# A change to a kernel

A Trainium2 kernel in raw Bass. Each change is traced through the code before it is run; then its result is given, and at the end why.

## The inputs

From the reference program:

~~~python
D_MODEL = 1024
BATCH = 1
SEQ = 256
DEPTH = 1
DEC_BATCH = 8
DEC_SEQ = 16
PAST_LEN = 512
CHUNK = 64
DK_A = 128
DV_A = 128
H_A = (D_MODEL // 2) // DV_A
QK_A = H_A * DK_A
V_A = H_A * DV_A
QKV_A = 2 * QK_A + V_A
CONV_W = 4
N_B = 64
H_B = (D_MODEL // 2) // N_B
D_B = H_B * N_B
W_LORA = 64
A_LORA = 64
G_LORA = 128
SHIFT_W = 3 * D_B + W_LORA + A_LORA + G_LORA
OFF_ALPHA = QKV_A
OFF_BETA = OFF_ALPHA + H_A
OFF_Z = OFF_BETA + H_A
OFF_RWKV = OFF_Z + V_A
OFF_MERGE = OFF_RWKV + SHIFT_W
IN_W = OFF_MERGE + 2 * D_MODEL
N_EXPERTS = 64
TOP_K = 8
N_GROUPS = 8
TOPK_GROUPS = 4
D_EXPERT = 256
D_SHARED = 256
ROUTED_SCALE = 2.5
DN_ALPHA = (2 * DEPTH) ** 0.25
DN_BETA = (8 * DEPTH) ** -0.25
LN_EPS = 1e-5
GN_EPS = 64e-5
RMS_EPS = 1e-6
kernel_name = 'hybrid_gdn_rwkv7_moe_stream_step'
~~~

The reference program's inputs, by name, type and shape:

~~~text
x_prompt: float32 [1, 256, 1024]
x_sample: float32 [8, 16, 1024]
c_prompt: float32 [1, 1024]
c_sample: float32 [8, 1024]
state_gdn_conv: float32 [1, 8, 3, 1536]
state_gdn: float32 [1, 8, 4, 128, 128]
state_rwkv_shift: float32 [1, 8, 1, 1792]
state_rwkv: float32 [1, 8, 8, 64, 64]
w_ada: float32 [1, 1024, 6144]
b_ada: float32 [1, 6144]
w_in: float32 [1, 1024, 5896]
conv_w: float32 [1, 4, 1536]
a_log: float32 [1, 4]
dt_bias: float32 [1, 4]
gdn_norm_w: float32 [1, 128]
mu_shift: float32 [1, 1792]
w0: float32 [1, 512]
w2: float32 [1, 64, 512]
a0: float32 [1, 512]
a2: float32 [1, 64, 512]
g2: float32 [1, 128, 512]
k_k: float32 [1, 512]
k_a: float32 [1, 512]
r_k: float32 [1, 8, 64]
lnx_g: float32 [1, 512]
lnx_b: float32 [1, 512]
p_a: float32 [1, 512, 1024]
p_b: float32 [1, 512, 1024]
w_o: float32 [1, 1024, 1024]
ln1_g: float32 [1, 1024]
ln1_b: float32 [1, 1024]
router_w: float32 [1, 1024, 64]
router_bias: float32 [1, 64]
we_gate: float32 [1, 64, 1024, 256]
we_up: float32 [1, 64, 1024, 256]
we_down: float32 [1, 64, 256, 1024]
ws_gate: float32 [1, 1024, 256]
ws_up: float32 [1, 1024, 256]
ws_down: float32 [1, 256, 1024]
ln2_g: float32 [1, 1024]
ln2_b: float32 [1, 1024]
~~~

## The kernel

This version passes the check below. Parts that the changes do not touch are left out, as marked.

~~~python
import concourse.bass as bass
from concourse import mybir
from contextlib import ExitStack
F32 = mybir.dt.float32
I32 = mybir.dt.int32
ALU = mybir.AluOpType
ACT = mybir.ActivationFunctionType
AX = mybir.AxisListType
P = 128
D = 1024
KC = D // P
SEQ = 256
NSEQ, LS = 8, 16
TILES = 3
T = TILES * P
HA = 4
HB, NB = 8, 64
PAIRS = HB // 2
DB = HB * NB
QKV = 3 * HA * P
QB = QKV // P
SHIFT_W = 3 * DB + 64 + 64 + 128
RB = SHIFT_W // P
OFF_ALPHA = QKV
OFF_Z = QKV + 2 * HA
OFF_RWKV = OFF_Z + HA * P
OFF_MERGE = OFF_RWKV + SHIFT_W
# ... lines 28 to 31 left out
LN_EPS, GN_EPS, RMS_EPS, L2_EPS = 1e-5, 64e-5, 1e-6, 1e-6
EXP_NEG_HALF = 0.6065306597126334
QW = 3 + SEQ + NSEQ * (LS + 3)
# ... lines 35 to 38 left out
RING = 3
# ... lines 40 to 44 left out
N_SOLO = 16
SOLO, PAIR = P, 64
# ... lines 47 to 52 stand in the diff
    out = [(r,) for r in range(N_FIX)]
    for i, pair in enumerate(pairs):
# ... lines 55 to 67 left out
def hybrid_kernel(nc, x_prompt, x_sample, c_prompt, c_sample, state_gdn_conv, state_gdn,
# ... lines 69 to 74 left out
    with ctx:
# ... lines 76 to 78 left out
        def S(name):
            if name not in sems:
                sems[name] = ctx.enter_context(nc.semaphore(name))
            return sems[name]
# ... lines 83 to 85 left out
            def do(self, ins, name=None, hold=True):
                name = name or self.own
                self.n[name] = self.n.get(name, 0) + 1
                ins.then_inc(S(name), 1)
                if hold:
                    self.eng.wait_ge(S(name), self.n[name])
        def flat(t, n, off=0):
            names = "abcd"[:len(t.shape) - 1]
            ap = t[tuple([slice(None)] * len(t.shape))]
            if len(names) > 1:
                ap = ap.rearrange(f"p {' '.join(names)} -> p ({' '.join(names)})")
            return ap[:, off:off + n]
        ident = sb("ident", [P, P])
        ones = sb("ones", [P, P])
        blk64 = sb("blk64", [P, P])
# ... lines 101 to 103 left out
        seq_rows = sb("seq_rows", [P, NSEQ])
# ... lines 105 to 107 left out
        a_neg = sb("a_neg", [P, HA])
        dtb = sb("dtb", [P, HA])
        gnw = sb("gnw", [P, P])
        lnx = sb("lnx", [P, 2, DB])
# ... lines 112 to 118 stand in the diff
        qkv = qr[:, 0:QB * QW].rearrange("p (b t) -> p b t", b=QB)
        rwp = qr[:, QB * QW:].rearrange("p (b t) -> p b t", b=RB)
        zs = sb("zs", [P, TILES, DB])
        gate = sb("gate", [P, TILES, DB])
        ring = sb("ring", [P, RING, KC, 512])
# ... lines 124 to 130 left out
        F1, F3 = F13[:, 0], F13[:, 1]
# ... lines 132 to 134 left out
        e_seq = sb("e_seq", [P, PAIRS, NSEQ])
# ... lines 136 to 139 left out
        inv = sb("inv", [P, 4, 3, 512])
        xs = sb("xs", [P, TILES, D])
# ... lines 142 to 145 left out
        eg = sb("eg", [P, 40])
        neg_eg = sb("neg_eg", [P, HA])
        stat = sb("stat", [P, 3, 16])
# ... lines 149 to 170 left out
        XT, YW = [flat(inv, 1536, 3072 + 1536 * i).rearrange("p (g x) -> p g x", g=3) for i in range(2)]
# ... lines 172 to 174 left out
        sq = flat(inv, 2 * PAIRS * T, 2 * PAIRS * T).rearrange("p (b t) -> p b t", b=8)
        w2a2 = flat(MT, DB, 2560)
        g2_sb = flat(MT, DB, 3072)
        rs_tmp = flat(MT, 2 * T, 1792).rearrange("p (a t) -> p a t", a=2)
# ... lines 179 to 189 stand in the diff
        last_out = flat(inv, 512, 4608)
        yT = flat(inv, 2 * PAIRS * T).rearrange("p (w b t) -> p w b t", w=2, b=4)
        ga_rows = flat(inv, 2048, 3072)[0:9, :]
        sg = flat(ring, 16 * T).rearrange("p (b t) -> p b t", b=16)
        mg_w = [flat(ring, 2048, 16 * T + 2048 * i).rearrange("p (k n) -> p k n", k=KC) for i in range(3)]
# ... lines 195 to 239 left out
        bank = [ctx.enter_context(nc.psum_tensor(f"bank{i}", [P, 512], F32)) for i in range(8)]
# ... lines 241 to 245 left out
        for key, banks in MG_STEPS.items():
            MG_STEPS[key] = [(mg_n + i, bk) for i, bk in enumerate(banks)]
            mg_n += len(banks)
# ... lines 249 to 256 stand in the diff
            return slice(t * P, (t + 1) * P)
        def col(c):
            return par[:, c:c + 1]
        w_in_v = w_in[0].rearrange("(k p) n -> p k n", p=P)
# ... lines 261 to 266 left out
        RING_SEQ = [("ada", i) for i in range(N_ADA1)]
# ... lines 268 to 270 left out
        def ring_use(n):
            kind, i = RING_SEQ[n]
# ... lines 273 to 277 left out
        NP_Z, NP_QKV, NP_MG, NP_END = RB, RB + 3, RB + QB + 3, RB + QB + 3 + 16
# ... lines 279 to 297 left out
        def _(pool):
            st = Steps(pool, "pool_chain")
            def fill(ap, value):
                st.do(pool.memset(ap, value))
            def where(ap, pattern, base, cm, op=ALU.is_ge, other=0.0):
                st.do(pool.affine_select(out=ap, in_=ap, compare_op=op, fill=other, base=base,
                                         pattern=pattern, channel_multiplier=cm))
# ... lines 305 to 344 left out
            fill(masks[:, :, :, :], 1.0)
            for kind in range(2):
                where(masks[:, kind, 0, :], [[1, P]], 0, -1, ALU.is_gt)
                where(masks[:, kind, 1, :], [[1, P]], 0, -1)
# ... lines 349 to 368 stand in the diff
                            channel_multiplier=0, allow_small_or_imprecise_dtypes=True))
# ... lines 370 to 425 left out
        def _(sp_):
            def load(dst, src, name):
                sp_.dma_start(dst, src).then_inc(S(name), 16)
            load(c_sb[0:1, :], c_prompt, "c_in")
            load(c_sb[1:9, :], c_sample, "c_in")
            def ring_load(n):
# ... lines 432 to 434 left out
                kind, i = RING_SEQ[n]
# ... lines 436 to 446 left out
            for n in range(RING, len(RING_SEQ)):
# ... lines 448 to 454 stand in the diff
                         state_rwkv[0, s, h:HB:2].rearrange("b v k -> v b k"), "rwkv_in")
            for w in range(4):
# ... lines 457 to 463 left out
                else:
                    for b in range(RB):
                        sp_.dma_start(shift_p[0, 0, :, tok(b)], last_out[9 * b:9 * b + 1, tok(w)]).then_inc(S("out"), 16)
# ... lines 467 to 485 stand in the diff
            load(pab[0], p_a[0].rearrange("(k p) n -> p k n", p=P), "ring0")
# ... lines 487 to 493 stand in the diff
                              ).then_inc(S("out"), 16)
            n_out += 48
            sp_.wait_ge(S("proj_mm"), NP_END)
# ... lines 497 to 526 left out
            def load_out(n):
                slot = (n + 1) % N_SLOT
                if n >= N_SLOT:
                    sp_.wait_ge(S("r_dn_mm"), TASK_OF[n - N_SLOT] + 1)
# ... lines 531 to 537 stand in the diff
            sp_.wait_ge(S("x_turned"), 18)
# ... lines 539 to 568 left out
            for t in range(TILES):
# ... lines 570 to 575 stand in the diff
            st = Steps(act, "act_chain")
            def load(dst, src, name):
                act.dma_start(dst, src).then_inc(S(name), 16)
            def f(out, in_, func, name=None, hold=True, **kw):
                st.do(act.activation(out, in_, func, **kw), name, hold)
# ... lines 581 to 583 left out
            def root(ap, k):
                act.wait_ge(S("var_in"), k)
                f(ap, ap, ACT.Sqrt, "var_root", hold=False)
# ... lines 587 to 598 left out
            def mod_rows(n):
# ... lines 600 to 602 left out
                for j in range(4):
                    rows = slice(32 * j, 32 * j + 9)
# ... lines 605 to 613 left out
            def projected(n):
                act.wait_ge(S("proj_mm"), n + 1)
# ... lines 616 to 623 left out
            def merge_gates(steps):
                for b, bk in steps:
                    act.wait_ge(S("proj_mm"), NP_MG + b + 1)
# ... lines 627 to 646 left out
            for t in range(3):
                act.wait_ge(S("proj_mm"), NP_Z + t + 1)
# ... lines 649 to 678 left out
            for i in range(8):
                act.wait_ge(S("z_turned"), i + 1)
                f(flat(ring, 512, 4096 + 512 * i), bank[4 + i % 4][:, :], ACT.Copy, "z_ev", hold=False)
            for q, t in enumerate(ORDER):
                act.wait_ge(S("gc"), q + 1)
                f(eg[:, :], gc[:, :], ACT.Exp, "decay_exp", hold=False)
# ... lines 685 to 695 stand in the diff
                        half = slice(64 * a, 64 * a + 64)
                        f(XT[half, g].rearrange("p (h i) -> p h i", h=4)[:, :, half],
                          XTp[half, g].rearrange("p (h i) -> p h i", h=4), ACT.Copy, "xt_full", hold=False)
# ... lines 699 to 724 stand in the diff
                f(ga_rows[:, 512 * i:512 * i + 512], bank[[4, 5, 6, 4][i]][0:9, :], ACT.Copy, "ga_r", hold=False)
            act.wait_ge(S("merged"), 8)
            for i, (kind, j) in enumerate(GA_STEPS):
# ... lines 728 to 767 left out
            def out_half(j):
# ... lines 769 to 771 left out
                act.activation(obuf[j % 2][:, 0:512], bank[4][:, :], ACT.Copy).then_inc(S("r_oA"), 1)
            for j in range(N_TASK):
# ... lines 774 to 780 left out
                act.activation(actT[:, j % 2, :], gu_bank(j)[:, 0:2 * P], ACT.Copy).then_inc(S("r_actT"), 1)
            out_half(N_TASK - 1)
            act.wait_ge(S("route"), R_MOST)
            with act.If(act.value_load(most[0:1, 0:1], min_val=0, max_val=T) > PAIR):
                def left(r, first, g):
# ... lines 786 to 791 left out
                    act.activation(actT[:, 0, :], bank[2][:, 0:2 * P], ACT.Copy).then_inc(S("r_actT"), 1)
                    act.wait_ge(S("r_dn_mm"), g + 1 + N_TASK)
                    act.activation(obuf[0][:, 0:512], bank[4][:, :], ACT.Copy).then_inc(S("r_oA"), 1)
# ... lines 795 to 798 left out
        def _(dve):
            st = Steps(dve, "dve_chain")
            V = nc.vector
            def tt(out, a, b, op, name=None, hold=True):
                st.do(V.tensor_tensor(out, a, b, op), name, hold)
            def ts(out, a, s1, s2, op0, op1=None, name=None, hold=True):
                if op1 is None:
                    st.do(V.tensor_scalar(out, a, s1, None, op0), name, hold)
                else:
                    st.do(V.tensor_scalar(out, a, s1, s2, op0, op1), name, hold)
# ... lines 809 to 814 left out
            def over(ap, n):
                return ap.unsqueeze(2).broadcast_to([P, ap.shape[1], n])
            def inv_root(ap, scale, eps, k):
                ts(ap, ap, scale, eps, ALU.mult, ALU.add, "var_in")
                dve.wait_ge(S("var_root"), k)
                st.do(V.reciprocal(ap, ap))
# ... lines 821 to 839 left out
            def modulate(before, shift, scale, banks, tiles=range(TILES)):
                for i in range(6):
# ... lines 842 to 845 left out
                    src = bank[banks[i]][:, :].rearrange("p (k t) -> p k t", k=4)
# ... lines 847 to 850 left out
                    else:
                        src, out = [v.rearrange("p k (s t) -> p k s t", s=NSEQ) for v in (src, out)]
# ... lines 853 to 937 left out
            for b in range(8):
                dve.wait_ge(S("len_all"), PAIRS + b + 1)
                stt(qkv[:, b, 0:T], qkv[:, b, 0:T], P ** -0.5 if b < 4 else 1.0, bank[b % 4][:, 0:T],
                    ALU.mult, ALU.mult, "len_used")
            dve.wait_ge(S("sp_ln"), 1)
            ts(sp_tmp[:, 0], sp_tmp[:, 0], 0.0, None, ALU.max)
# ... lines 944 to 949 stand in the diff
                dve.wait_ge(S("g_mm"), q + 1)
# ... lines 951 to 956 left out
                dve.wait_ge(S("decay_exp"), 2 * q + 2)
                dve.wait_ge(S("decay_exp"), 2 * q + 1)
# ... lines 959 to 967 left out
                for h in range(HB):
                    dve.wait_ge(S("rw_mm"), HB * q + h + 1)
# ... lines 970 to 975 left out
                for l in range(LEVELS[q]):
# ... lines 977 to 984 left out
                    for g in range(3):
# ... lines 986 to 998 left out
                        if l < LEVELS[q] - 1:
                            xe = level_half(Xp[:, g], l, 0)
# ... lines 1001 to 1014 stand in the diff
                tt(Ot.rearrange(four, h=4), bank[1][:, :].rearrange(four, h=4), over(eg[:, 0:4], P), ALU.mult)
# ... lines 1016 to 1023 left out
                if t < 2:
                    for h in range(4):
# ... lines 1026 to 1068 stand in the diff
                    dve.wait_ge(S("out"), 16 * 52)
                cp(Y, bank[4][:, :])
                if t < 2:
                    tt(Zb[:, :].rearrange(four, h=4), bank[5][:, :].rearrange(four, h=4),
                       blk64[:, :].unsqueeze(1).broadcast_to([P, 4, P]), ALU.mult)
                    tt(Zb[:, :], Zb[:, :], Zp, ALU.add)
                    tt(Zb[:, :].rearrange(four, h=4), Zb[:, :].rearrange(four, h=4), over(e_tot[:, :, t], P),
# ... lines 1076 to 1099 stand in the diff
                rsum(mu8, Yh)
                ts(mu8, mu8, 1.0 / NB, None, ALU.mult)
                tt(Yh, Yh, over(mu8, NB), ALU.subtract)
# ... lines 1103 to 1111 left out
                tt(gate[:, t, :], gate[:, t, :], Y, ALU.mult, "branch_done")
            for i in range(6):
# ... lines 1114 to 1120 stand in the diff
                dve.wait_ge(S("pb_mm"), c + 1)
                tt(mtmp[:, 1], bank[2 + c % 2][:, 0:T], sg[:, 8 + c, :], ALU.mult)
                tt(merged[:, c, :], mtmp[:, 0], mtmp[:, 1], ALU.add, "merged")
            def layernorm(t, src_banks, which, name, rest=None):
                kind = int(t == 2)
                for j in range(2):
                    half = slice(512 * j, 512 * j + 512)
                    src = src_banks[j]
                    if rest is not None:
                        tt(lt[:, half], src, rest[:, half], ALU.add, "y_used" if j else None)
                        src = lt[:, half]
# ... lines 1132 to 1138 left out
                rows = (ln1_rows, ln2_rows)[which]
# ... lines 1140 to 1231 left out
            def out_half(j):
# ... lines 1233 to 1235 left out
                V.tensor_copy(obuf[j % 2][:, 512:1024], bank[5][:, :]).then_inc(S("r_oD"), 1)
# ... lines 1237 to 1262 left out
            with dve.If(dve.value_load(most[0:1, 0:1], min_val=0, max_val=T) > PAIR):
                def left(r, first, g):
# ... lines 1265 to 1281 left out
                    V.tensor_copy(obuf[0][:, 512:1024], bank[5][:, :]).then_inc(S("r_oD"), 1)
# ... lines 1283 to 1293 left out
        def _(pe):
            st = Steps(pe, "pe_chain")
            mm, tr = nc.tensor.matmul, nc.tensor.transpose
            def sig(ins, name):
                st.do(ins, name, hold=False)
# ... lines 1299 to 1314 left out
            def ring_wait(n):
                u = n % RING
                ring_n[u] += 1
                pe.wait_ge(S(f"ring{u}"), 16 * ring_n[u])
# ... lines 1319 to 1325 left out
            def turn_modulation(n):
                pe.wait_ge(S("ada_row"), n + 1)
                if 6 <= n < 10:
                    half = slice(64 * (n % 2), 64 * (n % 2) + 64)
# ... lines 1330 to 1386 left out
            for b in range(PAIRS):
                for w in range(2):
# ... lines 1389 to 1392 left out
                    half = slice(64 * w, 64 * w + 64)
# ... lines 1394 to 1416 left out
            pe.wait_ge(S("len_used"), PAIRS)
# ... lines 1418 to 1436 left out
            for b in range(8):
                if b >= 4:
                    pe.wait_ge(S("len_used"), PAIRS + b - 3)
                sig(mm(bank[b % 4][:, 0:T], ident[0:8, b:b + 1].broadcast_to([8, P]), len_rows,
                       start=True, stop=True), "len_all")
            pe.wait_ge(S("len_used"), PAIRS + 8)
            pe.wait_ge(S("last_q"), QB)
            for w in range(4):
                if w < 3:
                    src = last_q[:, 4 * w:4 * w + 4, :, :].rearrange("p b s w -> p (b s w)")
                else:
                    src = last_r[:, :, :].rearrange("p b s -> p (b s)")
                sig(tr(bank[w][0:src.shape[1], 0:P], src, ident[:, :]), "last_t")
            pe.wait_ge(S("rwkv_in"), 16 * 16)
            pe.wait_ge(S("proj_ev"), NP_MG)
            for i in range(8):
                if i >= 4:
                    pe.wait_ge(S("z_ev"), i - 3)
# ... lines 1455 to 1457 left out
            pe.wait_ge(S("z_ev"), 8)
            pe.wait_ge(S("last_ev"), 4)
            pe.wait_ge(S("gdn_in"), 16)
            pe.wait_ge(S("F_ready"), 1)
            mg_done = [0]
            def merge_gates(steps):
                for b, bk in steps:
                    i = b // 2
                    if b % 2 == 0:
                        pe.wait_ge(S(f"ring{i % 3}"), 16 * (RING_BASE[i % 3] + i // 3 + 1))
# ... lines 1468 to 1477 left out
            for q, t in enumerate(ORDER):
# ... lines 1479 to 1484 stand in the diff
                v_ = [qkv[:, 8 + h, tok(t)] for h in range(4)]
                pe.wait_ge(S("gb"), q + 1)
                for h in range(4):
                    mm(bank[6][:, tok(h)], gb[:, tok(h)], masks[:, kind, 1, :], start=True, stop=True)
# ... lines 1489 to 1503 left out
                for b in range(PAIRS):
                    if b >= 2:
                        pe.wait_ge(S("rw_mat"), HB * q + 2 * b - 2)
                    for i in range(4):
                        for j in range(2):
                            half = slice(64 * j, 64 * j + 64)
# ... lines 1510 to 1515 left out
                halves = [slice(0, 64), slice(64, 128)]
# ... lines 1517 to 1520 left out
                for l in range(min(LEVELS[q], 6)):
                    for g in range(3):
# ... lines 1523 to 1525 left out
                        elif g:
                            pe.wait_ge(S("rw_mat"), HB * q + 4 * g)
# ... lines 1528 to 1569 left out
                if t < 2:
                    for h in range(4):
                        mm(bank[0][:, tok(h)], k_[h], Sg[:, tok(h)], start=True, stop=True)
# ... lines 1573 to 1584 stand in the diff
                for h in range(4):
                    last = tr(bank[3][:, tok(h)], k_[h], ident[:, :])
# ... lines 1587 to 1592 left out
                pe.wait_ge(S("vn"), q + 1)
                if t < 2:
                    for h in range(4):
                        mm(bank[6][:, tok(h)], Kd[:, tok(h)], vn[:, tok(h)], start=True, stop=True)
# ... lines 1597 to 1619 stand in the diff
                    return slice(NB * h, NB * h + NB)
# ... lines 1621 to 1651 stand in the diff
                    for h in (2 * b, 2 * b + 1):
                        hc = head_cols(h)
                        mm(bank[4][:, hc], MT[:, h, P:2 * P], sp[:, hc], start=(t == 2), stop=False)
                        last = mm(bank[4][:, hc], MT[:, h, 3 * P:4 * P], vt[:, hc], start=False,
                                  stop=(t == 2 or h % 2 == 1))
# ... lines 1657 to 1680 stand in the diff
                last = tr(bank[0][:, tok(b)], Zb[:, tok(b)], ident[:, :])
            sig(last, "z_turned")
            for i in range(6):
                if i >= 3:
                    pe.wait_ge(S("yT"), i - 2)
                src = (zs if i < 3 else gate)[:, i % 3, :]
# ... lines 1687 to 1693 stand in the diff
                sig(last, "ga_t")
# ... lines 1695 to 1715 left out
            def spread(i):
                kind, j = GA_STEPS[i]
# ... lines 1718 to 1934 left out
~~~

## The check

Each version is built for the chip and then run in the instruction-level simulator with its race detector on. The run must end, and the outputs must be finite and agree with the reference within bounds. A version can fail by a data race, a semaphore race, a deadlock, NaN or inf, wrong values, a read of memory that it has not written, or a refusal by the build. The simulator fills memory that was never written with NaN and refuses most reads of bytes that still belong to an earlier tile. The race detector takes semaphore waits and drains, with what follows from them, as order. Queue order serves between TensorE's matmuls and transposes, except in the row-tile case below; on another engine it does not order a compute instruction's write after an earlier compute instruction's read, whatever the distance. It also counts as data races, when nothing orders them, two engines on one PSUM bank and 32-partition quadrant, reads included; two matmuls from different row tiles of one tiling mode into one bank and quadrant; and two Pool instructions in which different Q7 cores both read or both write the same 16 partitions, the cores being counted from each operand's start partition. A wait on an engine's compute instruction covers its earlier compute instructions. Most reads of SBUF or PSUM bytes last written under another tensor's name are refused, padding included.

## Change 1, to the kernel above

~~~diff
--- before.py
+++ after.py
@@ -47,6 +47,7 @@
 KEY_FIX = 25000
 R_TOK, R_CHOSEN, R_GATES, R_PERM, R_PICKED, R_IDS, R_ROWS, R_MOST = range(1, 9)
 M_SCORE, M_COUNT, M_PERM, M_POS = range(1, 5)
+PREP_ZRAW, PREP_XT, PREP_FR, PREP_F, PREP_S, PREP_Z = 1, 2, 4, 6, 6, 14
 def expert_tasks():
     pairs = [(r, r + 1) for r in range(N_SOLO, NE, 2)]
     solos = [(r,) for r in range(N_FIX, N_SOLO)]
@@ -112,7 +113,9 @@
         w_ab = sb("w_ab", [P, KC, 2 * HA])
         hx = sb("hx", [P, 4096])
         hT = hx[:, 0:KC * T].rearrange("p (k t) -> p k t", k=KC)
-        seq_cols = hx[:, KC * T:4096].rearrange("p (s c) -> p s c", s=NSEQ)
+        col_par = hx[:, KC * T:KC * T + 2 * P].rearrange("p (a c) -> p a c", a=2)
+        sp = hx[:, KC * T + 2 * P:KC * T + 2 * P + 512]
+        row_par = hx[:, KC * T + 768:KC * T + 770]
         cT = sb("cT", [P, KC, 9])
         modT = sb("modT", [P, 48, 9])
         qr = sb("qr", [P, QB * QW + RB * RW])
@@ -179,11 +182,16 @@
         DT = flat(xs, 512)
         Vt, R, vn, Kd, Ot = [flat(xs, 512, 512 * i) for i in range(1, 6)]
         gb = Ot
-        vt, F3t, F4t, Zp, W1n, sp = [flat(xs, 512, 512 * i) for i in range(6)]
+        vt, F3t, F4t, Zp, W1n = [flat(xs, 512, 512 * i) for i in range(5)]
         Ss = flat(ring, 4096).rearrange("p (s h v) -> p s h v", s=NSEQ, h=HA)
         Zs = flat(ring, 4096, 4096).rearrange("p (s b v) -> p s b v", s=NSEQ, b=PAIRS)
         Zraw = flat(ring, 4096, 8192).rearrange("p (s b v) -> p s b v", s=NSEQ, b=PAIRS)
-        sm = flat(ring, 4096, 8192).rearrange("p (a w s c) -> p a w s c", a=2, w=2, s=NSEQ)
+        kqm = flat(ring, 2048, 8192).rearrange("p (b a c) -> p b a c", b=8, a=2)
+        frm = flat(ring, 2048, 10240).rearrange("p (b a c) -> p b a c", b=8, a=2)
+        vnm = flat(ring, 1024, 8192).rearrange("p (a c) -> p a c", a=2)
+        spm = vnm
+        vtm = flat(ring, 1024, 9216).rearrange("p (a c) -> p a c", a=2)
+        zst = flat(ring, 2048, 10240).rearrange("p (s b k) -> p s b k", s=NSEQ, b=PAIRS)
         zout = flat(MT, 512)
         head_rows = NT[0:8, :]
         len_rows = flat(MT, T, 1792 + T)[0:8, :]
@@ -249,8 +257,11 @@
         GA_STEPS = [(kind, j) for kind in range(2) for j in range(2)]
         def level_half(ap, l, odd):
             return ap.rearrange("p (b two x) -> p b two x", two=2, x=1 << l)[:, :, odd, :]
-        def upd_bank(h, j):
-            return (6 if h % 2 == 0 else 2) + j
+        RT_BANK = [[7, 0, 1], [0, 2, 3]]
+        def kind_of(t):
+            return int(t == 2)
+        UPD_BANK, ZST_BANK = [1, 4, 6, 7], [1, 5, 6, 7]
+        ROW32 = [slice(32 * j, 32 * j + 32) for j in range(4)]
         def seqs(ap, n=LS):
             return ap.rearrange("p (s t) -> p s t", s=NSEQ)
         def tok(t):
@@ -349,20 +360,45 @@
             diagonal(masks[:, 1, :, :].rearrange("p a (b c) -> p a b c", b=NSEQ), [[0, 2]], NSEQ, LS)
             fill(same_seq[:, :], 1.0)
             diagonal(same_seq[:, :].rearrange("p (b c) -> p b c", b=NSEQ), [], NSEQ, LS)
-            fill(seq_cols[:, :, :], 1.0)
-            where(seq_cols[:, :, :], [[-LS, NSEQ], [1, P]], 0, 0)
-            where(seq_cols[:, :, :], [[LS, NSEQ], [-1, P]], LS - 1, 0)
+            fill(col_par, 0.0)
+            by_par = col_par.rearrange("p a (j w x) -> p a j w x", w=2, x=LS)
+            for a in range(2):
+                fill(by_par[:, a, :, a, :], 1.0)
             fill(seq_rows[:, :], 1.0)
             where(seq_rows[:, :], [[-LS, NSEQ]], 0, 1)
             where(seq_rows[:, :], [[LS, NSEQ]], LS - 1, -1)
+            st.do(pool.tensor_tensor(row_par, seq_rows[:, 0:2], seq_rows[:, 2:4], ALU.add))
+            for i in (4, 6):
+                st.do(pool.tensor_tensor(row_par, row_par, seq_rows[:, i:i + 2], ALU.add))
             fill(Sg[:, :], 0.0)
             fill(Zb[:, :], 0.0)
             n_const[0] = st.n["pool_chain"]
             pool.wait_ge(S("proj_mm"), NP_MG)
             pool.wait_ge(S("ab_mm"), 1)
-            st.do(pool.memset(flat(ring, 4096, 8192), 0.0), "zraw_clear")
+            st.do(pool.memset(flat(ring, 4096, 8192), 0.0), "seq_prep")
             pool.wait_ge(S("len_mm"), 2)
-            st.do(pool.memset(XT, 0.0), "xt_clear")
+            st.do(pool.memset(XT, 0.0), "seq_prep")
+            pool.wait_ge(S("z_turned"), 8)
+            pool.wait_ge(S("F_ready"), 1)
+            for w, src in enumerate((F1, rwp[:, 0:4, :])):
+                st.do(pool.tensor_tensor(frm[:, 4 * w:4 * w + 4],
+                                         src[:, :, tok(2)].unsqueeze(2).broadcast_to([P, 4, 2, P]),
+                                         col_par.unsqueeze(1).broadcast_to([P, 4, 2, P]), ALU.mult), "seq_prep")
+            pool.wait_ge(S("rw_mm"), HB)
+            for src in (F3, rwp[:, 4:8, :]):
+                v = src[:, :, tok(2)].rearrange("p b (s t) -> p b s t", s=NSEQ)
+                st.do(pool.tensor_tensor(v, v, e_seq[:, :, :].unsqueeze(3).broadcast_to([P, PAIRS, NSEQ, LS]),
+                                         ALU.mult), "seq_prep")
+            pool.wait_ge(S("seq_mm"), HA)
+            pool.wait_ge(S("decay_exp"), 1)
+            for h in range(HA):
+                st.do(pool.tensor_tensor(Ss[:, :, h, :], Ss[:, :, h, :],
+                                         eg[:, 8 + 8 * h:16 + 8 * h].unsqueeze(2).broadcast_to([P, NSEQ, P]),
+                                         ALU.mult), "seq_prep")
+            for b in range(PAIRS):
+                pool.wait_ge(S("seq_mm"), HA + b + 1)
+                st.do(pool.tensor_tensor(Zs[:, :, b, :], Zs[:, :, b, :],
+                                         e_seq[:, b, :].unsqueeze(2).broadcast_to([P, NSEQ, P]), ALU.mult), "seq_prep")
             pool.wait_ge(S("inv_x"), INV0[2] + 3 * LEVELS[2])
             st.do(pool.iota(key_row, pattern=[[-1, NE]], base=0, channel_multiplier=0, allow_small_or_imprecise_dtypes=True))
             st.do(pool.iota(key_row[:, 0:N_FIX], pattern=[[-KEY_FIX - 1, N_FIX]], base=KEY_FIX * N_FIX,
@@ -448,7 +484,7 @@
                 ring_load(n)
             sp_.wait_ge(S("proj_mm"), NP_MG)
             load(Ss, state_gdn[0].rearrange("s h k v -> k s h v"), "gdn_in")
-            sp_.wait_ge(S("zraw_clear"), 1)
+            sp_.wait_ge(S("seq_prep"), PREP_ZRAW)
             for h in range(2):
                 for s in range(NSEQ):
                     load(Zraw[64 * h:64 * h + 64, s, :, 64 * h:64 * h + 64],
@@ -467,19 +503,23 @@
                         sp_.dma_start(shift_s[0, :, 0, tok(b)], last_out[9 * b + 1:9 * b + 9, tok(w)]).then_inc(S("out"), 16)
             n_out = 16 * (24 + 28)
             sp_.wait_ge(S("out"), n_out)
-            sp_.wait_ge(S("seq_ev"), HA)
-            sp_.dma_start(gdn_s[0].rearrange("s h k v -> k s h v"), Ss).then_inc(S("out"), 16)
-            sp_.wait_ge(S("z_ev"), 16)
+            sp_.wait_ge(S("seq_ev"), 8)
+            sp_.dma_start(gdn_s[0].rearrange("s h k v -> k s h v"), Ss).then_inc(S("gdn_in"), 16)
+            def mg_load(i):
+                load(mg_w[i % 3], w_in_v[:, :, OFF_MERGE + 256 * i:OFF_MERGE + 256 * (i + 1)], f"ring{i % 3}")
+            sp_.wait_ge(S("z_upd"), 4)
+            mg_load(0)
+            mg_load(1)
+            sp_.wait_ge(S("zst_ev"), 4)
             for h in range(2):
                 for s in range(NSEQ):
                     sp_.dma_start(rwkv_s[0, s, h:HB:2].rearrange("b v k -> v b k"),
-                                  Zraw[64 * h:64 * h + 64, s, :, 64 * h:64 * h + 64]).then_inc(S("out"), 16)
-            n_out += 16 * 17
-            sp_.wait_ge(S("out"), n_out)
-            for i in range(8):
-                if i >= 3:
-                    sp_.wait_ge(S("proj_mm"), NP_MG + 2 * (i - 3) + 2)
-                load(mg_w[i % 3], w_in_v[:, :, OFF_MERGE + 256 * i:OFF_MERGE + 256 * (i + 1)], f"ring{i % 3}")
+                                  zst[64 * h:64 * h + 64, s, :, :]).then_inc(S("rwkv_in"), 16)
+            sp_.wait_ge(S("rwkv_in"), 16 * 32)
+            mg_load(2)
+            for i in range(3, 8):
+                sp_.wait_ge(S("proj_mm"), NP_MG + 2 * (i - 3) + 2)
+                mg_load(i)
             sp_.wait_ge(S("branch_done"), 3)
             for i in range(2):
                 sp_.wait_ge(S(f"ring{i}"), 16 * RING_MG[i])
@@ -487,7 +527,7 @@
             load(pab[1], p_b[0].rearrange("(k p) n -> p k n", p=P), "ring1")
             sp_.dma_start(gdn_p[0, 0].rearrange("h k v -> k h v"),
                           Sg[:, :].rearrange("p (h v) -> p h v", h=4)).then_inc(S("out"), 16)
-            sp_.wait_ge(S("z_ev"), 17)
+            sp_.wait_ge(S("z_ev"), 9)
             for h in range(2):
                 sp_.dma_start(rwkv_p[0, 0, h:HB:2].rearrange("b v k -> v b k"),
                               zout.rearrange("p (b k) -> p b k", b=4)[64 * h:64 * h + 64, :, 64 * h:64 * h + 64]
@@ -531,7 +571,7 @@
                 sp_.dma_start(wd_w[slot], dyn_out(we_down, expert[n])).then_inc(S(f"r_wd{slot}"), 16)
             sp_.wait_ge(S("x1"), 3)
             sp_.wait_ge(S("gat_mm"), 4)
-            sp_.wait_ge(S("gdn_in"), 32)
+            sp_.wait_ge(S("gdn_in"), 48)
             for n in range(3):
                 load_in(n)
                 load_out(n)
@@ -570,6 +610,7 @@
                 sp_.wait_ge(S("y_ready"), t + 1)
                 dst = y_p[0, tok(t), :] if t < 2 else y_s.rearrange("s t d -> (s t) d")
                 sp_.dma_start(dst, xs[:, t, :]).then_inc(S("out"), 16)
+            sp_.wait_ge(S("gdn_in"), 48)
             sp_.wait_ge(S("out"), n_out + 48)
         @block.scalar
         def _(act):
@@ -685,11 +726,11 @@
                 act.wait_ge(S("dt"), q + 1)
                 f(DT, DT, ACT.Exp, "decay_exp", hold=False)
                 if q == 1:
-                    act.wait_ge(S("out"), 16 * (52 + 17))
+                    act.wait_ge(S("gdn_in"), 32)
                 mg(q, "g")
                 mg(q, "kq")
                 if q == 0:
-                    act.wait_ge(S("xt_clear"), 1)
+                    act.wait_ge(S("seq_prep"), PREP_XT)
                 for g in range(3):
                     act.wait_ge(S("inv_x"), INV0[q] + 3 * (min(LEVELS[q], 6) - 1) + g + 1)
                     for a in range(2):
@@ -699,26 +740,37 @@
                 act.wait_ge(S("kv_t"), q + 1)
                 f(Vt, bank[2][:, :], ACT.Copy, "vt_a", hold=False)
                 mg(q, "kv")
-                root(stat[:, 0, 0:4], 2 * q + 1)
+                if t == 2:
+                    act.wait_ge(S("vn"), 1)
+                    for a in range(2):
+                        f(vnm[:, a, :], vn, ACT.Copy, "seq_rhs", hold=False, scale=row_par[:, a:a + 1])
+                else:
+                    root(stat[:, 0, 0:4], 2 * q + 1)
                 mg(q, "av")
                 for i, dst in enumerate((vt, F3t, F4t)):
                     act.wait_ge(S("rt_t"), 3 * q + i + 1)
-                    f(dst, bank[[7, 0, 1][i]][:, :], ACT.Copy, "rtok", hold=False)
+                    f(dst, bank[RT_BANK[kind_of(t)][i]][:, :], ACT.Copy, "rtok", hold=False)
+                if t == 2:
+                    act.wait_ge(S("rtok"), 1)
+                    for a in range(2):
+                        f(vtm[:, a, :], vt, ACT.Copy, "seq_rhs", hold=False, scale=row_par[:, a:a + 1])
                 act.wait_ge(S("w1_mm"), q + 1)
-                f(W1n, bank[2][:, :], ACT.Copy, "w1n", hold=False, scale=-1.0)
+                f(Zp if t == 2 else W1n, bank[2][:, :], ACT.Copy, "w1n", hold=False, scale=-1.0)
+                if t == 2:
+                    root(stat[:, 0, 0:4], 2 * q + 1)
                 act.wait_ge(S("sp_mm"), q + 1)
-                act.wait_ge(S("gdn_done"), q + 1)
                 f(sp, bank[3][:, :], ACT.Copy, "sp", hold=False)
+                if t == 2:
+                    for a in range(2):
+                        f(spm[:, a, :], bank[3][:, :], ACT.Copy, "seq_rhs", hold=False, scale=row_par[:, a:a + 1])
                 mg(q, "ry")
-                if t < 2:
-                    root(stat[:, 1, 0:8], 2 * q + 2)
-                else:
-                    for i in range(8):
-                        if i == 4:
-                            root(stat[:, 1, 0:8], 2 * q + 2)
-                        act.wait_ge(S("z_turned"), 8 + i + 1)
-                        f(flat(ring, 512, 8192 + 512 * i), bank[i % 4][:, :], ACT.Copy, "z_ev", hold=False)
-            act.wait_ge(S("z_turned"), 17)
+                root(stat[:, 1, 0:8], 2 * q + 2)
+                if t == 2:
+                    for j in range(4):
+                        act.wait_ge(S("z_upd"), j + 1)
+                        f(zst[:, 2 * j:2 * j + 2].rearrange("p s b k -> p (s b k)"), bank[ZST_BANK[j]][:, :],
+                          ACT.Copy, "zst_ev", hold=False)
+            act.wait_ge(S("z_turned"), 9)
             f(zout, bank[0][:, :], ACT.Copy, "z_ev", hold=False)
             for i in range(4):
                 act.wait_ge(S("ga_t"), i + 1)
@@ -944,6 +996,13 @@
             tt(sp_tmp[:, 0], sp_tmp[:, 0], sp_tmp[:, 2], ALU.add)
             tt(g_log[:, :, :], sp_tmp[:, 0], a_neg[:, :].unsqueeze(1).broadcast_to([P, 3, HA]), ALU.mult)
             ts(g_log[:, :, :], g_log[:, :, :], -1.0, None, ALU.mult)
+            def add_update(r):
+                dve.wait_ge(S("seq_prep"), PREP_S + 2 * r + 2)
+                dve.wait_ge(S("seq_upd"), r + 1)
+                for j in range(4):
+                    sl = Ss[:, 2 * j:2 * j + 2, 2 * r:2 * r + 2, :]
+                    tt(sl, sl, bank[UPD_BANK[j]][:, :].rearrange("p (h s v) -> p s h v", h=2, s=2), ALU.add,
+                       "seq_ev", hold=False)
             for q, t in enumerate(ORDER):
                 kind = int(t == 2)
                 cp(gb.rearrange("p (h i) -> p h i", h=4), over(g_log[:, t, :], P), "gb")
@@ -1001,14 +1060,11 @@
                             tt(xe, xe, bank[3 + g][:, 0:128].rearrange(packed, x=1 << l), ALU.subtract, hold=False)
                         xo = level_half(XTp[:, g], l, 1)
                         tt(xo, xo, bank[g][:, 0:128].rearrange(packed, x=1 << l), ALU.subtract, "inv_x", hold=False)
-                if t == 2:
-                    for h in range(HA):
-                        if h >= 2:
-                            dve.wait_ge(S("seq_mm"), h - 1)
-                        for w in range(2):
-                            src = qkv[:, 4 * (1 - w) + h, tok(2)]
-                            tt(sm[:, h % 2, w], src.unsqueeze(1).broadcast_to([P, NSEQ, P]), seq_cols[:, :, :],
-                               ALU.mult, "seq_in" if w else None, hold=False)
+                    if t == 2 and l in (1, 2):
+                        w = l - 1
+                        dve.wait_ge(S("z_turned"), 8)
+                        tt(kqm[:, 4 * w:4 * w + 4], qkv[:, 4 * w:4 * w + 4, tok(2)].unsqueeze(2).broadcast_to([P, 4, 2, P]),
+                           col_par.unsqueeze(1).broadcast_to([P, 4, 2, P]), ALU.mult, "seq_in", hold=False)
                 dve.wait_ge(S("kv_t"), q + 1)
                 four = "p (h i) -> p h i"
                 tt(Kd.rearrange(four, h=4), bank[3][:, :].rearrange(four, h=4), over(eg[:, 4:8], P), ALU.mult)
@@ -1026,43 +1082,21 @@
                         stt(Sg[:, tok(h)], Sg[:, tok(h)], eg[:, 8 + 8 * h:9 + 8 * h], bank[6][:, tok(h)],
                             ALU.mult, ALU.add)
                 else:
-                    def by_seq(h):
-                        if h >= 2:
-                            dve.wait_ge(S("seq_upd"), h - 1)
-                        tt(sm[:, h % 2, 0], vn[:, tok(h)].unsqueeze(1).broadcast_to([P, NSEQ, P]),
-                           over(seq_rows[:, :], P), ALU.mult, "seq_rhs", hold=False)
-                    by_seq(0)
-                    for h in range(4):
-                        if h < 3:
-                            by_seq(h + 1)
-                        tt(Ss[:, :, h, :], Ss[:, :, h, :], over(eg[:, 8 + 8 * h:16 + 8 * h], P), ALU.mult)
-                        dve.wait_ge(S("seq_upd"), h + 1)
-                        for j in range(2):
-                            sl = Ss[:, 4 * j:4 * j + 4, h, :]
-                            tt(sl, sl, bank[upd_bank(h, j)][:, :].rearrange("p (s v) -> p s v", s=4), ALU.add,
-                               "seq_ev" if j else None, hold=False)
+                    add_update(0)
                 if t < 2:
                     tt(Zp.rearrange(four, h=4), Zb[:, :].rearrange(four, h=4), over(e_mid[:, :, t], P), ALU.mult, "zp")
-                else:
-                    def pair_in(b):
-                        if b >= 2:
-                            dve.wait_ge(S("seq_mm"), HA + b - 1)
-                        for w, src in enumerate((F1[:, b, tok(2)], rwp[:, b, tok(2)])):
-                            tt(sm[:, b % 2, w], src.unsqueeze(1).broadcast_to([P, NSEQ, P]), seq_cols[:, :, :],
-                               ALU.mult, "seq_in" if w else None, hold=False)
-                    pair_in(0)
-                    pair_in(1)
                 O2 = YW[:, 2]
                 tt(O2, Ot, Ot, ALU.mult)
                 rsum(stat[:, 0, 0:4], O2.rearrange(four, h=4))
-                inv_root(stat[:, 0, 0:4], 1.0 / P, RMS_EPS, 2 * q + 1)
+                ts(stat[:, 0, 0:4], stat[:, 0, 0:4], 1.0 / P, RMS_EPS, ALU.mult, ALU.add, "var_in")
+                if t == 2:
+                    add_update(1)
+                dve.wait_ge(S("var_root"), 2 * q + 1)
+                st.do(V.reciprocal(stat[:, 0, 0:4], stat[:, 0, 0:4]))
                 tt(Ot.rearrange(four, h=4), Ot.rearrange(four, h=4), over(stat[:, 0, 0:4], P), ALU.mult)
                 tt(Ot.rearrange(four, h=4), Ot.rearrange(four, h=4),
                    gnw[:, :].unsqueeze(1).broadcast_to([P, 4, P]), ALU.mult)
                 tt(zs[:, t, :], zs[:, t, :], Ot, ALU.mult, "gdn_done")
-                if t == 2:
-                    pair_in(2)
-                    pair_in(3)
                 dve.wait_ge(S("ry_mm"), q + 1)
                 Y, Y2 = YW[:, 0], YW[:, 1]
                 if q == 0:
@@ -1076,24 +1110,6 @@
                        ALU.mult)
                 else:
                     tt(Y, Y, bank[0][:, :], ALU.add)
-                    def pair_by_seq(b):
-                        if b >= 2:
-                            dve.wait_ge(S("seq_upd"), HA + b - 1)
-                        for w, src in enumerate((sp, vt)):
-                            tt(sm[:, b % 2, w], src[:, tok(b)].unsqueeze(1).broadcast_to([P, NSEQ, P]),
-                               over(seq_rows[:, :], P), ALU.mult, "seq_rhs" if w else None, hold=False)
-                    upd = flat(inv, 1024).rearrange("p (s v) -> p s v", s=NSEQ)
-                    pair_by_seq(0)
-                    for b in range(PAIRS):
-                        if b < PAIRS - 1:
-                            pair_by_seq(b + 1)
-                        dve.wait_ge(S("seq_upd"), HA + b + 1)
-                        for j in range(2):
-                            tt(upd[:, 4 * j:4 * j + 4, :],
-                               bank[upd_bank(b, j)][:, :].rearrange("p (s v) -> p s v", s=4),
-                               blk64[:, :].unsqueeze(1).broadcast_to([P, 4, P]), ALU.mult)
-                        tt(upd, upd, Zs[:, :, b, :], ALU.add)
-                        tt(Zs[:, :, b, :], upd, over(e_seq[:, b, :], P), ALU.mult, "seq_ev")
                 eight = "p (h v) -> p h v"
                 Yh, Y2h = Y.rearrange(eight, h=8), Y2.rearrange(eight, h=8)
                 mu8, rs8 = stat[:, 0, 0:8], stat[:, 1, 0:8]
@@ -1114,7 +1130,7 @@
                 dve.wait_ge(S("y_t"), i + 1)
                 cp(yT[:, i // 3, :, tok(i % 3)], bank[[7, 2, 3][i % 3]][:, :].rearrange("p (b t) -> p b t", b=4), "yT")
             dve.wait_ge(S("proj_ev"), NP_END)
-            dve.wait_ge(S("out"), 16 * (52 + 17 + 3))
+            dve.wait_ge(S("out"), 16 * (52 + 3))
             for c in range(8):
                 dve.wait_ge(S("pa_mm"), c + 1)
                 tt(mtmp[:, 0], bank[[0, 1, 4, 5][c % 4]][:, 0:T], sg[:, c, :], ALU.mult)
@@ -1479,6 +1495,8 @@
                 kind = int(t == 2)
                 if q:
                     pe.wait_ge(S("branch_done"), q)
+                if q == 1:
+                    pe.wait_ge(S("zst_ev"), 4)
                 mg_left()
                 q_ = [qkv[:, h, tok(t)] for h in range(4)]
                 k_ = [qkv[:, 4 + h, tok(t)] for h in range(4)]
@@ -1573,12 +1591,13 @@
                     for h in range(4):
                         mm(bank[1][:, tok(h)], q_[h], Sg[:, tok(h)], start=True, stop=True)
                 else:
+                    pe.wait_ge(S("seq_in"), 2)
                     for h in range(4):
-                        pe.wait_ge(S("seq_in"), h + 1)
                         for w in range(2):
-                            for s in range(NSEQ):
-                                last = mm(bank[w][:, tok(h)], sm[:, h % 2, w, s, :], Ss[:, s, h, :],
-                                          start=(s == 0), stop=(s == NSEQ - 1))
+                            for a in range(2):
+                                for j, rows in enumerate(ROW32):
+                                    last = mm(bank[w][rows, tok(h)], kqm[:, 4 * (1 - w) + h, a, rows],
+                                              Ss[:, 2 * j + a, h, :], start=(a == 0), stop=(a == 1))
                         sig(last, "seq_mm")
                 for h in range(4):
                     tr(bank[2][:, tok(h)], v_[h], ident[:, :])
@@ -1597,23 +1616,21 @@
                 for h in range(4):
                     last = mm(bank[5][:, tok(h)], aT[:, tok(h)], vn[:, tok(h)], start=True, stop=True)
                 sig(last, "av_mm")
-                if t == 2:
-                    for h in range(4):
-                        pe.wait_ge(S("seq_rhs"), h + 1)
-                        if h >= 2:
-                            pe.wait_ge(S("seq_ev"), h - 1)
-                        for j in range(2):
-                            last = mm(bank[upd_bank(h, j)][:, :], Kd[:, tok(h)],
-                                      sm[:, h % 2, 0, 4 * j:4 * j + 4, :].rearrange("p s v -> p (s v)"),
-                                      start=True, stop=True)
-                        sig(last, "seq_upd")
+                def update_states(r):
+                    for h in (2 * r, 2 * r + 1):
+                        for j, rows in enumerate(ROW32):
+                            last = mm(bank[UPD_BANK[j]][:, 256 * (h % 2):256 * (h % 2) + 256], Kd[rows, tok(h)],
+                                      vnm[rows, :, tok(h)], start=True, stop=True)
+                    sig(last, "seq_upd")
                 mg(q, "av")
                 mg_left()
                 if t == 2:
-                    pe.wait_ge(S("seq_ev"), HA)
+                    pe.wait_ge(S("seq_rhs"), 2)
+                    update_states(0)
+                    pe.wait_ge(S("seq_prep"), PREP_F)
                 for i, src in enumerate((rwp[:, 8:12, :], F3, rwp[:, 4:8, :])):
                     for b in range(PAIRS):
-                        last = tr(bank[[7, 0, 1][i]][:, tok(b)], src[:, b, tok(t)], ident[:, :])
+                        last = tr(bank[RT_BANK[kind][i]][:, tok(b)], src[:, b, tok(t)], ident[:, :])
                     sig(last, "rt_t")
                 pe.wait_ge(S("rtok"), 3 * q + 3)
                 def head_cols(h):
@@ -1621,31 +1638,37 @@
                 xt_h = [XT[:, 1 + h // 4][:, tok(h % 4)] for h in range(HB)]
                 if t < 2:
                     pe.wait_ge(S("zp"), q)
+                if t == 2:
+                    pe.wait_ge(S("seq_prep"), PREP_FR)
                 for b in range(PAIRS):
                     if t < 2:
                         mm(bank[2][:, tok(b)], F1[:, b, tok(t)], Zp[:, tok(b)], start=True, stop=False)
                     else:
-                        pe.wait_ge(S("seq_in"), HA + b + 1)
-                        for s in range(NSEQ):
-                            mm(bank[0][:, tok(b)], sm[:, b % 2, 1, s, :], Zs[:, s, b, :],
-                               start=(s == 0), stop=(s == NSEQ - 1))
-                        for s in range(NSEQ):
-                            last = mm(bank[2][:, tok(b)], sm[:, b % 2, 0, s, :], Zs[:, s, b, :],
-                                      start=(s == 0), stop=False)
+                        for w, bk in ((1, 0), (0, 2)):
+                            for a in range(2):
+                                for j, rows in enumerate(ROW32):
+                                    last = mm(bank[bk][rows, tok(b)], frm[:, 4 * w + b, a, rows], Zs[:, 2 * j + a, b, :],
+                                              start=(a == 0), stop=(a == 1 and w == 1))
                         sig(last, "seq_mm")
                     for h in (2 * b, 2 * b + 1):
                         last = mm(bank[2][:, head_cols(h)], MT[:, h, 2 * P:3 * P], vt[:, head_cols(h)],
                                   start=False, stop=(h % 2 == 1))
                 sig(last, "w1_mm")
+                if t == 2:
+                    pe.wait_ge(S("seq_ev"), 4)
+                    update_states(1)
                 pe.wait_ge(S("w1n"), q + 1)
                 for h in range(HB):
-                    last = mm(bank[3][:, head_cols(h)], xt_h[h], W1n[:, head_cols(h)], start=True, stop=True)
+                    last = mm(bank[3][:, head_cols(h)], xt_h[h], (Zp if t == 2 else W1n)[:, head_cols(h)],
+                              start=True, stop=True)
                 sig(last, "sp_mm")
                 pe.wait_ge(S("sp"), q + 1)
                 if t < 2:
                     for b in range(PAIRS):
                         mm(bank[5][:, tok(b)], F3t[:, tok(b)], sp[:, tok(b)], start=True, stop=False)
                         mm(bank[5][:, tok(b)], F4t[:, tok(b)], vt[:, tok(b)], start=False, stop=True)
+                if t == 2:
+                    pe.wait_ge(S("seq_ev"), 8)
                 for b in range(PAIRS):
                     if t < 2:
                         mm(bank[4][:, tok(b)], rwp[:, b, tok(t)], Zp[:, tok(b)], start=True, stop=False)
@@ -1657,24 +1680,23 @@
                 sig(last, "ry_mm")
                 mg(q, "ry")
                 if t == 2:
-                    for b in range(PAIRS):
-                        pe.wait_ge(S("seq_rhs"), HA + b + 1)
-                        if b >= 2:
-                            pe.wait_ge(S("seq_ev"), HA + b - 1)
-                        for j in range(2):
-                            for w, tk in enumerate((F3t, F4t)):
-                                last = mm(bank[upd_bank(b, j)][:, :], tk[:, tok(b)],
-                                          sm[:, b % 2, w, 4 * j:4 * j + 4, :].rearrange("p s v -> p (s v)"),
-                                          start=(w == 0), stop=(w == 1))
-                        sig(last, "seq_upd")
-                    pe.wait_ge(S("seq_ev"), HA + PAIRS)
-                    for i in range(8):
-                        if i >= 4:
-                            pe.wait_ge(S("z_ev"), 8 + i - 3)
+                    pe.wait_ge(S("seq_rhs"), 6)
+                    def z_out(j, a, b, half):
+                        return bank[ZST_BANK[j]][half, 256 * a + 64 * b:256 * a + 64 * b + 64]
+                    pe.wait_ge(S("seq_prep"), PREP_Z)
+                    for a in range(2):
                         for b in range(PAIRS):
-                            last = tr(bank[i % 4][:, tok(b)], Zs[:, i, b, :], ident[:, :])
-                        sig(last, "z_turned")
-                    pe.wait_ge(S("z_ev"), 16)
+                            for tk, mk in ((F3t, spm), (F4t, vtm)):
+                                for h in (2 * b, 2 * b + 1):
+                                    for j, rows in enumerate(ROW32):
+                                        mm(z_out(j, a, b, halves[h % 2]), mk[rows, a, head_cols(h)],
+                                           tk[rows, head_cols(h)], start=(tk is F3t), stop=False)
+                            for j in range(4):
+                                for half in halves:
+                                    last = mm(z_out(j, a, b, half), Zs[half, 2 * j + a, b, half], ident[half, half],
+                                              start=False, stop=True)
+                                if a == 1 and b == PAIRS - 1:
+                                    sig(last, "z_upd")
             pe.wait_ge(S("branch_done"), 3)
             mg_left()
             for b in range(PAIRS):
@@ -1687,7 +1709,7 @@
                 for b in range(4):
                     last = tr(bank[[7, 2, 3][i % 3]][:, tok(b)], src[:, tok(b)], ident[:, :])
                 sig(last, "y_t")
-            pe.wait_ge(S("z_ev"), 17)
+            pe.wait_ge(S("z_ev"), 9)
             for i in range(4):
                 for b in range(4):
                     last = tr(bank[[4, 5, 6, 4][i]][0:9, tok(b)], modT[:, [16, 20, 40, 44][i] + b, :], ident[:, :])
~~~

### Trace

1. Hunks in order.
   - PREP_* constants name counts of `seq_prep`.
   - `seq_cols` gives way to `col_par`, `sp` and `row_par` in `hx`.
   - `sp` leaves `xs`. `sm` becomes `kqm`, `frm`, `vnm`/`spm`, `vtm` and `zst` in ring columns 8192–12288.
   - RT_BANK, UPD_BANK, ZST_BANK and ROW32 replace `upd_bank`.
   - Pool gains parity masks, products into `frm`, and in-place scaling of F3, `rwp[:,4:8]`, `Ss` and `Zs`.
   - SP moves two stores to `gdn_in` and `rwkv_in`, and issues merge loads earlier.
   - ACT gains `vnm`, `vtm`, `spm` and `zst` copies and drops a `gdn_done` wait.
   - DVE gains `add_update` and `kqm`, and loses the per-sequence products.
   - PE uses column tiles for state reads and row tiles for state updates.

2. Space in `hx`. KC*T = 3072. `col_par` takes 3072–3328, `sp` 3328–3840, `row_par` 3840–3842, all inside 4096 and disjoint. The ring ends at 12288. `kqm` is 8192–10240, `frm` and `zst` are 10240–12288, `vnm`/`spm` 8192–9216, `vtm` 9216–10240. No view runs out of range.

3. `seq_prep` counts. The Zraw clear makes 1, XT 2, two `frm` products 4, the two scalings 6, `Ss` 7–10, `Zs` 11–14. `PREP_S + 2*r + 2` gives 8 and 10, covering heads 0–1 and 2–3. PREP_Z is 14. Every increment comes from Pool with a hold, so the count has one meaning.

4. Is Zraw overwritten while still read? DVE waits `z_turned` 8 before `kqm`, and Pool waits the same before `frm`. Those eight turns are PE's only reads of Zraw, before the q loop. The DVE insertion needs levels 1 and 2 at t=2; 16-token sequences need four levels, though LEVELS is left out.

5. Masks. `by_par[:, a, :, a, :]` sets tokens 32j+16a..+15. For j=2, a=1 that is 80–95, sequence 5, paired with `Ss[:, 5]`. Adding seq_rows pairs 0:2, 2:4, 4:6 and 6:8 gives even and odd row masks. ACT waits `seq_prep` 2 before using `row_par`, so it is written.

6. Column tiles. For h=0, w=0 the a=0 matmuls start quadrants 0–3 of bank 0, and a=1 accumulates. The Trainium skill's PSUM page says a start clears bits over the bank for the written quadrants only. The next head starts after this group is complete, so no partial sum is lost. The pair reads do the same; the MT matmuls with start=False land where bits are set in bank 2.

7. Row tiles in `update_states`. Row tile j writes only UPD_BANK[j]: banks 1, 4, 6, 7. Heads 2r and 2r+1 take columns 0–255 and 256–511, each a finished product. `p (h s v) -> p s h v` matches [h, a, v], and `Ss[:, 2j:2j+2, 2r:2r+2]` matches it. Partitions 0/32/64/96 are legal. The `vnm[rows, :, tok(h)]` operand is 3-D against a 2-D output with 256 elements per partition in each; acceptance rests on the builder.

8. Bank hand-over. Update 0 waits `seq_rhs` 2, behind `vn` 1. Bank 1's read into Ot sits near there, and the exact order is left out; t<2 also reuses bank 1 for the third turn after `vn`. Update 1 waits `seq_ev` 4. Bank 4 for RY waits `seq_ev` 8. Turns at t=2 use banks 0, 2, 3, whose earlier readers precede the `vn` chain.

9. Does ACT's second and third read of bank 3 for `spm` meet a PE write? After `sp`, PE writes bank 4, then waits `seq_rhs` 6 and uses banks 1, 5, 6, 7. `mg(0,"ry")` has its step table left out, but merge weights are not loaded before `z_upd` 4, so it can hold nothing at q=0.

10. Operand lifetimes in `xs`. Kd is at 2048, still read by update 1, so at t=2 W1 goes to Zp, the old `vn` at 1536. ACT writes it after `w1_mm`, which covers PE's `av` reads; its own `vnm` copy finished before PE could issue update 0. `spm` replaces `vnm` after `sp_mm`, later than update 1 on PE. `sp` no longer overlaps Ot, so the dropped `gdn_done` wait guarded nothing else visible.

11. The state output. `spm^T F3t + vtm^T F4t + Zs^T` equals the old sum if F3, F4 and Zs carry `e_seq`; Pool applies it to all. The F3/F4 scaling waits `rw_mm` HB, so MT used unscaled values. For j=2 a 32-row tile at 64 writes bank 6, and then a 64-row tile at 0 accumulates onto its partitions 0–63. Is that a row-tile conflict? Bank 6 quadrants 0–1 see row tile 64 of the 32-row mode and tile 0 of the 64-row mode. Within either mode each bank and quadrant sees one row tile only, so the stated same-mode conflict is absent. Cross-mode ordering remains the doubtful point.

12. Start flags there. Each (a, b) starts both halves with F3t, accumulates F4t, then the identity product; other columns are complete. `z_upd` is raised four times, at a=1, b=3, on half 1 of each bank. The copy into `zst[:,2j:2j+2]` matches 256a+64b+k.

13. Deadlock trial. DVE `add_update(1)` needs update 1; that needs `seq_ev` 4 and `rtok` 3. ACT reaches those turns before its root, which needs `var_in`, sent before `add_update(1)`. Pool's Zs scaling needs pair reads, which need only PREP_FR and `rtok`. No cycle appears.

14. DMA counts. `rwkv_in` is 256 after loads and 512 after stores: `16 * 32`. `mg_w[0]` covers the upper half of Zs, `mg_w[1]` the masked rows, both done at `z_upd` 4; `mg_w[2]` waits for the stores. ACT needs `gdn_in` 32 before writing `sg`. The later load bringing 48 is left out; SP's own place after `branch_done` 3 would keep it apart. `out` falls to 52+3, which matches.

15. Weighing: no certain fault stands. The riskiest access is the mixed 32/64-row accumulation in ZST_BANK, supported by one row tile per bank and quadrant in each mode; then the unseen `gdn_in` load. The forecast is a pass.

Verdict before the run: it passes the check (chance of passing: 70 in 100).

### Result

The version passed the check. It also gave the right result on a Trainium2 chip.

## Why change 1 passed

A near version failed with a data race:

~~~text
RaceCondition: Single-core race (core 0)
WRITE(xs) without proper synchronization with prior op READ(xs) which is PE instruction #1000, but this WRITE is only synchronized with PE instructions through #999.
Prior Instruction I-6821 :  PE Matmult wait:S[seq_ev]>=4 out=[dt.float32@bank1_set:[[512, 128], [1, 256]]] in=[dt.float32@ring_set+8448:[[12288, 32], [512, 2], [1, 128]], dt.float32@xs_set+2304:[[3072, 32], [1, 128]]] start_tensor_calc=True stop_tensor_calc=True tile_size=(32, 128) tile_position=(0, 0) 
[cut]
~~~

From that version to this one:

~~~diff
--- before.py
+++ after.py
@@ -756,5 +756,5 @@
                         f(vtm[:, a, :], vt, ACT.Copy, "seq_rhs", hold=False, scale=row_par[:, a:a + 1])
                 act.wait_ge(S("w1_mm"), q + 1)
-                f(W1n, bank[2][:, :], ACT.Copy, "w1n", hold=False, scale=-1.0)
+                f(Zp if t == 2 else W1n, bank[2][:, :], ACT.Copy, "w1n", hold=False, scale=-1.0)
                 if t == 2:
                     root(stat[:, 0, 0:4], 2 * q + 1)
@@ -1660,5 +1660,6 @@
                 pe.wait_ge(S("w1n"), q + 1)
                 for h in range(HB):
-                    last = mm(bank[3][:, head_cols(h)], xt_h[h], W1n[:, head_cols(h)], start=True, stop=True)
+                    last = mm(bank[3][:, head_cols(h)], xt_h[h], (Zp if t == 2 else W1n)[:, head_cols(h)],
+                              start=True, stop=True)
                 sig(last, "sp_mm")
                 pe.wait_ge(S("sp"), q + 1)
~~~

At t == 2 the tightest place is `f(Zp if t == 2 else W1n, ...)`. In `xs`, Kd and W1n are both columns 2048–2560; vn and Zp are both 1536–2048. ACT writes this copy after `w1_mm`. PE issues `update_states(1)` after that signal, and its matmuls read `Kd[rows, tok(h)]`. With Zp as target, ACT overwrites vn. PE's last vn reads, the `av_mm` products, precede `w1_mm`. ACT's own vnm copies signalled `seq_rhs` 2, which PE awaited before update 0. Kd therefore stays intact through update 1, and `sp_mm` reads Zp.

The near version wrote W1n. Its message names the unprotected read: operand `xs_set+2304` = 2048 + 256 is Kd at h=2, `ring_set+8448` = 8192 + 256 is vnm at the same head, bank1 is UPD_BANK[0], and it carries `wait:S[seq_ev]>=4`. That is the first matmul of update 1. The write was ordered only through PE #999, likely the `w1_mm` matmul. The message does not print the writing instruction; by the differing lines it is likely ACT's copy.

The deciding rule comes from the code and the message: a wait on `w1_mm` covers PE instructions up to it, not those issued after it.

The trace in hindsight. Step 10 decided it: "Kd is at 2048, still read by update 1", so W1 goes to Zp, whose old vn readers are covered.

Step 13 is false where pair reads "need only `PREP_FR` and `rtok`": in program order PE also passes `seq_in` 2, `seq_rhs` 2 and PREP_F = 6 first. No cycle follows, since Pool reaches 6 before its wait for `seq_mm`.

Steps 4, 8 and 14 rested partly on left-out lines (LEVELS, the order of bank 1's read into Ot against `vn`, the third `gdn_in` increment). The result settles those for this build, along with the 3-D operand in step 7 and the 32-row then 64-row accumulation in step 11, which passed both the check and the chip.

To carry over. When a change moves matmuls later on PE, past a semaphore that frees a buffer, check every operand of the moved matmuls against each aliased buffer written after that semaphore.
